# A change to a kernel

A Trainium2 kernel in raw Bass. Each change is traced through the code before it is run; then its result is given, and at the end why.

## The inputs

From the reference program:

~~~python
D_MODEL = 2048
BATCH = 1
SEQ = 256
DEPTH = 2
HEAD_DIM = 128
N_HEADS = D_MODEL // HEAD_DIM
BLOCK = 128
GRID_W = 64
ROW_WIN = 8
COL_WIN = 16
A_HEADS = N_HEADS // 2
B_HEADS = N_HEADS // 2
DIFF_QK_DIM = HEAD_DIM // 2
LAMBDA_INIT = 0.2
C_HEADS = N_HEADS // 2
C_PATTERNS = ((128, 1), (512, 4), (2048, 16))
C_GROUPS = len(C_PATTERNS)
D_HEADS = N_HEADS // 2
D_KV_HEADS = D_HEADS // 4
D_HALF_WINDOW = 128
ROPE_THETA = 500000.0
ROPE_FRACTION = 4
RMS_EPS = 1e-6
NEG_INF = -1e30
EVEN_IN_WIDTHS = (
    A_HEADS * HEAD_DIM, A_HEADS * HEAD_DIM, A_HEADS * HEAD_DIM, A_HEADS * HEAD_DIM,
    B_HEADS * 2 * DIFF_QK_DIM, B_HEADS * 2 * DIFF_QK_DIM, B_HEADS * HEAD_DIM, B_HEADS * HEAD_DIM,
)
EVEN_OUT = A_HEADS * HEAD_DIM + B_HEADS * HEAD_DIM
ODD_OUT = C_HEADS * HEAD_DIM + D_HEADS * HEAD_DIM
kernel_name = "hybrid_natten_diff_dilated_swa_encoder"
_drawn_inputs = setup_inputs
def setup_inputs(seed: int = 0) -> dict:
    key = jax.random.key(seed)
    ks = jax.random.split(key, 16)
    d = D_MODEL
    def nrm(k, shape, scale):
        return jax.random.normal(k, shape, jnp.float32) * scale
    even_in = sum(EVEN_IN_WIDTHS)
    odd_in = sum(ODD_IN_WIDTHS)
    return {
        "x": nrm(ks[0], (BATCH, SEQ, D_MODEL), 1.0),
        "l0_pre_g": 1.0 + nrm(ks[1], (d,), 0.05),
        "l0_w_in": nrm(ks[2], (d, even_in), d ** -0.5),
        "l0_rpb": nrm(ks[3], (A_HEADS, 2 * ROW_WIN - 1, 2 * COL_WIN - 1), 0.5),
        "l0_lam_q1": nrm(ks[4], (DIFF_QK_DIM,), 0.1),
        "l0_lam_k1": nrm(ks[5], (DIFF_QK_DIM,), 0.1),
        "l0_lam_q2": nrm(ks[6], (DIFF_QK_DIM,), 0.1),
        "l0_lam_k2": nrm(ks[7], (DIFF_QK_DIM,), 0.1),
        "l0_subln_g": 1.0 + nrm(ks[8], (HEAD_DIM,), 0.05),
        "l0_w_out": nrm(ks[9], (EVEN_OUT, d), EVEN_OUT ** -0.5),
        "l0_post_g": 1.0 + nrm(ks[10], (d,), 0.05),
        "l1_pre_g": 1.0 + nrm(ks[11], (d,), 0.05),
        "l1_w_in": nrm(ks[12], (d, odd_in), d ** -0.5),
        "l1_sink": nrm(ks[13], (D_HEADS,), 1.0),
        "l1_w_out": nrm(ks[14], (ODD_OUT, d), ODD_OUT ** -0.5),
        "l1_post_g": 1.0 + nrm(ks[15], (d,), 0.05),
    }
def setup_inputs(seed=0):
    import zlib
    import numpy as np
    out = dict(_drawn_inputs(seed))
    spreads = {}
    factors = {'l1_sink': 8.0}
    for name, (base, spread) in spreads.items():
        noise = np.random.default_rng([zlib.crc32(name.encode()), seed]).standard_normal(out[name].shape)
        drawn = base * np.exp(spread * noise) if base else spread * noise
        out[name] = jnp.asarray(drawn.astype(out[name].dtype))
    for name, factor in factors.items():
        out[name] = (out[name] * factor).astype(out[name].dtype)
    return out
~~~

## The kernel

This version passes the check below. Parts that the changes do not touch are left out, as marked.

~~~python
from contextlib import ExitStack
import numpy as np
import concourse.bass as bass
from concourse import mybir
ALU = mybir.AluOpType
ACT = mybir.ActivationFunctionType
AX_X = mybir.AxisListType.X
F32 = mybir.dt.float32
F32R = mybir.dt.float32r
P = 128
SEQ = 256
D_MODEL = 2048
NT = SEQ // P
KT = D_MODEL // P
NB = 512
CK = 4
CHUNKS = KT // CK
HEAD = 128
UH = NB // HEAD
# ... lines 20 to 22 left out
ROOT = (6, 5)
# ... lines 24 to 27 left out
QUAD = 32
QUADS = P // QUAD
# ... lines 30 to 43 left out
BODIES = (5, 8)
# ... lines 45 to 50 left out
GATE_SLOTS = (0, 1, 3, 5)
# ... lines 52 to 61 left out
PARTS = ((0, 0), (0, 1), (1, 0))
# ... lines 63 to 69 left out
class Unit:
    def __init__(self, kind, layer, body, index, step=0, mask=None):
        self.kind, self.layer, self.mask = kind, layer, mask
        self.step = step
        self.body = body + step
        self.index = index + step
        self.heads = 8 if kind == "D" else UH
        self.by_blocks = kind in ("A", "W", "G")
    def head(self, j):
        return CREDIT + UH * self.index + j
    def plain(self, j):
        return UH * self.index + j - (2 * UH if self.layer else 0)
    def diff(self, j):
        return UH * self.index + j - 2 * UH
    def at(self, j):
        return 5 + 2 * j if self.kind == "D" else 5 + 4 * j if self.kind == "B" else 4 + 4 * j
# ... lines 86 to 89 left out
ATTENTION = [
    ("A", 0, 1, 0, 1, None), ("A", 0, 2, 1, 1, None), ("B", 0, 3, 2, 1, None), ("B", 0, 4, 3, 1, None),
    ("W", 1, 1, 4, 2, "mask_w"), ("G", 1, 3, 6, 2, "mask_g1"), ("G", 1, 5, 8, 2, "mask_g2"),
    ("D", 1, 7, 10, 1, "mask_d"),
]
def build(nc, weights, x_turned, x_perm, consts, identity, pre_g, post_g, rpb, lam, subln, sink, out):
    with ExitStack() as ctx:
        def sb(name, shape, dt=F32):
            return ctx.enter_context(nc.sbuf_tensor(name, shape, dt))
# ... lines 99 to 101 left out
        raw = sb("raw", [P, RAW, CK * NB])
        w_hi = sb("w_hi", [P, SPLIT, CK * NB], F32R)
        w_lo = sb("w_lo", [P, SPLIT, CK * NB], F32R)
        act_hi = sb("act_hi", [P, KT, SEQ], F32R)
# ... lines 106 to 112 stand in the diff
            pass
        with nc.sbuf_tensor("q_hi", [P, 2, NT * UH, P], F32R) as q_hi:
            pass
        with nc.sbuf_tensor("mix_blocks", [P, 2, QUADS, CK, NT, QUAD], F32) as mix_blocks:
            pass
        sb("q_room", [P, NT * UH, P], F32R)
        k_hi = sb("k_hi", [P, QUADS, NT * UH * QUAD], F32R)
        with nc.sbuf_tensor("qk_raw", [P, QUADS, 2, NT * UH * QUAD], F32) as qk_raw:
            pass
        with nc.sbuf_tensor("mix_raw", [P, 2, QUADS, CK, NT, QUAD], F32) as mix_raw:
            pass
        qk_low = sb("qk_low", [P, QUADS, 2, NT * UH * QUAD], F32R)
        k_lo = qk_low[:, :, 1, :]
# ... lines 126 to 128 left out
        with nc.sbuf_tensor("lamv", [P, 4, 64], F32) as lamv, nc.sbuf_tensor("lamp", [P, 2, 64], F32) as lamp:
            pass
        p_blocks = sb("p_blocks", [P, 2 * SEQ])
        p_moved = nc.dram_tensor("p_moved", (UH, QUADS, QUADS, QUAD, NT * NT * QUAD), F32).ap()
        with nc.sbuf_tensor("shared_k", [P, 2, 2 * SEQ], F32R) as shared_k:
# ... lines 134 to 137 left out
        with nc.sbuf_tensor("q_lo", [P, 2, NT * UH, P], F32R) as q_lo:
# ... lines 139 to 176 left out
        squares = [unit[:, blk, :, :].rearrange("p t n -> p (t n)") for blk in range(3)] + [
            unit_out[:, :, :].rearrange("p t n -> p (t n)")]
        by_row = scores[:, :, :].rearrange("p a n -> p (a n)")[:, 0:3 * SEQ].rearrange("p (b n) -> p b n", n=SEQ)
        bias_in = mix[:, :, :].rearrange("p t n -> p (t n)")
        bias_a = resid[:, :, :].rearrange("p t n -> p (t n)")
        raw_by_tile = mix_raw[:, :, :, :, :, :].rearrange("p s a k t n -> p s (a k t n)").rearrange(
            "p s (k t a n) -> p s k t a n", k=CK, t=NT, n=QUAD)
# ... lines 184 to 186 left out
        blocks = postg[:, :].rearrange("p (j b n) -> p j b n", j=QUADS, b=2)
# ... lines 188 to 191 left out
        names = ("ident_in consts_in preg_in vecs_in resid_in postg_in out_sent "
                 "x_hi half_hi half_lo first_hi first_lo warm_in ones_in row_sums row_full hi_ready lo_ready chunk_used tile_done proj_ready roped rope_a "
                 "mix_turned sp_moved1 sp_moved0 pool_moved1 pool_moved0 turn_full turn_hi turn_taken qk_turned qk_in qk_hi qk_ready k_full k_split k_ready g_ready "
                 "s_full masked maxed negm_ready probs_ready sink_ready "
# ... lines 196 to 204 stand in the diff
        w_first = [sem(f"w_first{kt}") for kt in range(2)]
        x_in = {h: sem(f"x_in{h}") for h in range(2, 2 * CHUNKS)}
        x_new = [sem(f"x_new{t}") for t in range(NT)]
        landed = [sem(f"landed{i}") for i in range(RAW)]
# ... lines 209 to 211 left out
        def loops(eng, layer):
            yield None, 0, 0
            for kind, lay, body, index, count, mask in ATTENTION:
                if lay != layer:
                    continue
                if count == 1:
                    yield Unit(kind, lay, body, index, 0, mask), body, 0
                else:
                    with eng.Fori(0, count) as i:
                        yield Unit(kind, lay, body, index, i, mask), body, i
        def keys_of(src, j):
            return src.rearrange("p a (t h c) -> p t h a c", t=NT, h=UH)[:, :, j, :, :]
        def by_quads(dst):
            return dst.rearrange("p n (a c) -> p a n c", a=QUADS)
        def raw_quads(blk, rows=slice(0, P)):
            return qk_raw[rows, :, blk, :].rearrange("p a (n c) -> p a n c", c=QUAD)
        def turned_next(layer, u):
            first, end = (0, UNITS[0]) if layer == 0 else (UNITS[0], UNITS[1])
            at = first if u is None else u.index + 1
            return None if u is not None and (u.kind == "D" or layer == 0 and at == end) else at
        def turns(f):
            return f - 1
        def raw_rows(c):
            return mix_raw[:, c % 2, :, :, :, :].rearrange("p a k t n -> p (k t) a n")
        def in_rows(c, dst):
            return dst[:, c * CK:(c + 1) * CK, :].rearrange("p k (t a n) -> p (k t) a n", t=NT, n=QUAD)
# ... lines 238 to 243 stand in the diff
            for done in ("sp_moved", "pool_moved"):
                eng.wait_ge(S[f"{done}{c % 2}"], MOVE_DMAS * ((1 + c % 2) * layer + (c + 1) // 2))
        def move_mix(eng, layer, c, groups, done):
            eng.wait_ge(S["mix_turned"], 3 * layer + c)
            for a in groups:
                for q in range(QUADS):
                    rows = slice(q * QUAD, (q + 1) * QUAD)
                    dst = raw_by_tile[rows, c % 2, :, :, a, :] if layer == 0 else mix_raw[rows, c % 2, a, :, :, :]
                    eng.dma_start(dst, mix_blocks[a * QUAD:(a + 1) * QUAD, c % 2, q, :, :, :]).then_inc(S[f"{done}{c % 2}"], 16)
        block = ctx.enter_context(nc.Block())
        @block.sync
        def _(sp):
            def load_x(h):
                sp.dma_start(xT[:, 2 * h:2 * h + 2, :], x_turned[:, 2 * h:2 * h + 2, :]).then_inc(x_in[h], 16)
            for n, cols in enumerate(PIECES):
# ... lines 259 to 276 left out
            def gather(index):
                sp.wait_ge(S["qk_turned"], index + 1)
                for a in range(QUADS):
                    for j in range(QUADS):
                        sp.dma_start(qk_raw[j * QUAD:(j + 1) * QUAD, a, :, :], blocks[a * QUAD:(a + 1) * QUAD, j, :, :]).then_inc(
                            S["qk_in"], 16)
            def move_probs(u, j):
                n = (NT if u.kind == "G" else NT * NT) * QUAD
                sp.wait_ge(S["probs_turned"], u.head(j) + 1)
                sp.dma_start(p_moved[j, :, :, :, 0:n].rearrange("j a k n -> (a k) j n"),
                             p_blocks[:, 0:QUADS * n].rearrange("p (j n) -> p j n", j=QUADS)).then_inc(S["p_out"], 16)
# ... lines 288 to 315 left out
        def _(pool):
# ... lines 317 to 324 left out
            for half in range(2):
                src = bass.AP(rpb.tensor, (7 - 2 - half) * RPB_C + 15 - (GRID_W - 1),
                              [[1, GRID_W], [RPB_R * RPB_C, 8], [1, BIAS_RUN]])
                pool.dma_start(bias_in[half * 64:half * 64 + 64, 0:8 * BIAS_RUN].rearrange("p (h n) -> p h n", h=8),
                               src).then_inc(S["bias_in"], 16)
            def rotate(u, k, blk, cols, group):
# ... lines 331 to 333 left out
                v = unit[:, blk, :, 0:cols].rearrange("p t (g c) -> p t g c", c=group)
# ... lines 335 to 339 left out
                idx = (slice(None),) * 3
                first, second, whole = idx + (slice(0, h),), idx + (slice(h, width),), idx + (slice(0, width),)
                count = 2 * (u.index - 2) + k
                pool.tensor_tensor(rc, v[whole], cos.to_broadcast(shape), ALU.mult).then_inc(S["rope_a"], 1)
# ... lines 344 to 348 left out
                pool.tensor_tensor(v[whole], rc, rs, ALU.add).then_inc(S["roped"], 1)
            pool.wait_ge(S["consts_in"], 16)
            for layer in range(2):
                for u, _, _ in loops(pool, layer):
                    if u is None or u.kind == "A":
                        continue
                    turns = ((0, NB), (1, NB), (2, 2 * HEAD)) if u.kind == "D" else ((0, NB), (1, NB))
                    for k, (blk, cols) in enumerate(turns):
                        pool.wait_ge(S["proj_ready"], PROJ0[layer] + 3 * u.body - 2 + k)
                        pool.wait_ge(S["roped"], CREDIT + 2 * (u.index - 2) + k)
# ... lines 359 to 366 stand in the diff
                    pool.wait_ge(S["map1_full"], 2 * UH)
                    for t in range(NT):
                        pool.dma_start(resid[:, t, :], x_perm[t * P:(t + 1) * P, :]).then_inc(S["resid_in"], 16)
                else:
                    pool.wait_ge(S["masked"], UH * 10)
# ... lines 372 to 375 left out
        def _(pe):
            def products(g, buf, places, tiles, first, done=None, lower=None):
# ... lines 378 to 382 left out
                elif places[0] == (0, 0):
# ... lines 384 to 386 left out
                for n, (kk, t, a, w) in enumerate(terms):
# ... lines 388 to 401 left out
            def first_products(half):
                pair = (2 * half, 2 * half + 1)
                for kt in pair:
                    pe.wait_ge(S["x_hi"], kt + 1)
                    for w, part in ((w_hi, "hi"), (w_lo, "lo")):
                        if kt < CK - 1:
                            pe.wait_ge(S["first_" + part], kt + 1)
                        else:
                            pe.wait_ge(S[part + "_ready"], 1)
# ... lines 411 to 443 left out
            def turn_mix(layer, k):
                if k == 0:
                    pe.wait_ge(S["gate_done"], 4 * layer + 1)
                turn(16 * layer + 8 + k,
                     [mix[:, t, kt * P:(kt + 1) * P] for kt in (2 * k, 2 * k + 1) for t in range(NT)])
            def turn_shared_k(u):
                pe.wait_ge(S["roped"], CREDIT + 2 * (u.index - 2) + 3)
# ... lines 451 to 454 left out
            def score(u, j):
                if u.kind == "G":
                    pe.wait_ge(S["g_ready"], u.index - 5)
                elif u.kind == "D":
                    pe.wait_ge(S["qk_ready"], 2 * split_units(u) + j // UH + 1)
                    pe.wait_ge(S["k_ready"], 1)
                else:
                    pe.wait_ge(S["qk_ready"], 2 * split_units(u) + 2)
                if j > 0:
                    pe.wait_ge(S["masked"], u.plain(j))
                for t in range(NT):
                    mine = t * UH + j % UH
                    if u.kind == "G":
                        cols = slice(t * P, (t + 1) * P)
                        m = nc.tensor.matmul(Y[:, cols].rearrange("p (a c) -> p a c", a=QUADS), g_q[:, mine, :],
                                             keys_of(qk_raw[:, :, 1, :], j)[:, t, :, :], start=True, stop=True)
                        continue
                    cols = slice(t * SEQ, (t + 1) * SEQ)
                    for n, (a, b) in enumerate(PARTS):
                        mine_part = (q_hi, q_lo)[a][:, j // UH, mine, :]
                        if u.kind == "D":
                            m = nc.tensor.matmul(Y[:, cols], mine_part,
                                                 shared_k[:, b, j // UH * SEQ:(j // UH + 1) * SEQ],
                                                 start=(n == 0), stop=(n == len(PARTS) - 1))
                        else:
                            m = nc.tensor.matmul(Y[:, cols].rearrange("p (t a c) -> p t a c", t=NT, a=QUADS),
                                                 mine_part, keys_of((k_hi[:, :, :], k_lo)[b], j),
# ... lines 482 to 499 stand in the diff
                pe.wait_ge(S["probs_ready"], u.head(j) + 1)
                if j > 0:
                    pe.wait_ge(S["o_taken"], u.head(j))
                for t in range(NT):
# ... lines 504 to 507 left out
            def weigh(u, j):
# ... lines 509 to 511 left out
                col = 2 * HEAD + (j // UH) * HEAD if u.kind == "D" else j * HEAD
                for t in range(NT):
                    if u.kind == "G":
# ... lines 515 to 521 left out
            def attention(u, h):
                if u is None:
                    return
                if u.kind == "D" and h == 4:
# ... lines 526 to 528 left out
                for j in u.stages(h, 0):
                    if u.kind == "B":
# ... lines 531 to 533 left out
                if u.kind == "B":
# ... lines 535 to 540 left out
            for layer in range(2):
                if layer == 1:
                    turn_x(1)
                for u, b, i in loops(pe, layer):
                    for h in range(2 * BODY):
                        s, half = divmod(h, 2)
                        blk, c = divmod(s, CHUNKS)
                        if u is None and h < 8:
                            if layer == 1 and 1 <= h <= 6:
                                turn_x(h + 1)
# ... lines 551 to 557 stand in the diff
                                pe.wait_ge(S["proj_ready"], PROJ0[layer] + 3 * (b + i) + blk - 2)
                            elif layer == 1:
                                pe.wait_ge(S["y_scaled"], (3, 4, 2)[blk])
                        if layer == 0 and u is None and s == 0:
                            first_products(half)
                        elif layer == 0 and u is None and s < CHUNKS:
                            half_chunk(s, s % SPLIT, half, acc[0], c * CK, lower=h + 1)
                        elif u is None and s < CHUNKS:
                            c, t = START[h]
                            tile_chunk(CHUNK0[1] + c, (CHUNK0[1] + c) % SPLIT, t, acc[0], c * CK, lower=16 + h + 1)
                        else:
                            half_chunk(CHUNK0[layer] + BODY * (b + i) + s, (CHUNK0[layer] + s) % SPLIT, half,
                                       acc[blk], c * CK)
                B = BODIES[layer]
                g0 = CHUNK0[layer] + BODY * B
                for s in range(CHUNKS + len(OUT_ORDER) - 2):
                    n, c = (-1, s) if s < CHUNKS else OUT_ORDER[s - CHUNKS]
                    tiles = acc[0 if n < 0 else OUT_SET[n]]
                    for half in range(2):
# ... lines 577 to 580 left out
                        if half == 0 and c == 0:
                            if n < 3:
                                pe.wait_ge(S["proj_ready"], PROJ0[layer] + 3 * B + n - 1)
# ... lines 584 to 596 left out
        def _(act):
            def split_hi(at, i=0):
                if at >= ALL_CHUNKS:
                    return
                if at in HALVED:
                    for sem_in, cols, done in zip((half_in[at], landed[at]), HALVES, ("half_hi", "hi_ready")):
# ... lines 603 to 605 left out
                        nc.scalar.activation(w_hi[:, at % SPLIT, cols], raw[:, at, cols], ACT.Copy).then_inc(S[done], 1)
# ... lines 607 to 610 left out
                nc.scalar.activation(w_hi[:, at % SPLIT, :], raw[:, at % RAW, :], ACT.Copy).then_inc(S["hi_ready"], 1)
            def take(chunks, blk, dst):
                act.wait_ge(S["chunk_used"], chunks)
                for t in range(NT):
                    m = nc.scalar.activation(dst[:, t, :], acc[blk][t][:, :], ACT.Copy, scale=pre_r[:, t:t + 1])
                m.then_inc(S["proj_ready"], 1)
            def exps(u, j):
# ... lines 618 to 620 left out
                if j == 0:
                    act.wait_ge(S["unit_done"], CREDIT + u.index)
                    act.wait_ge(S["probs_turned"], u.head(0))
                w = P if u.kind == "G" else SEQ
# ... lines 625 to 629 left out
                if u.kind == "D":
# ... lines 631 to 636 left out
                    m = nc.scalar.activation(scores[:, c, t * SEQ:(t + 1) * SEQ], bank[1 - c][:, t * SEQ:(t + 1) * SEQ],
                                             ACT.Exp, bias=bneg[:, c, t:t + 1], scale=SCALE_B,
                                             accum_out=bsum[:, c, t:t + 1])
                m.then_inc(S[f"map{c}_exp"], 1)
# ... lines 641 to 651 stand in the diff
                else:
                    nc.scalar.activation(by_quads(q_hi[:, 0, :, :]), raw_quads(0), ACT.Copy).then_inc(S["qk_hi"], 1)
                if u.kind == "D":
                    nc.scalar.activation(by_quads(q_hi[:, 1, :, :]), raw_quads(1), ACT.Copy).then_inc(S["qk_hi"], 1)
                else:
                    nc.scalar.activation(k_hi[:, :, :], qk_raw[:, :, 1, :], ACT.Copy).then_inc(S["qk_hi"], 1)
            def order_pT(u, j):
                act.wait_ge(S["p_in"], 16 * QUADS * u.plain(j) + 16 * QUADS)
                act.wait_ge(S["o_full"], u.head(j))
                n = NT if u.kind == "G" else NT * NT
                nc.scalar.activation(pT[:, 0:n * P].rearrange("p (n a c) -> p a n c", a=QUADS, c=QUAD),
                                     probs[:, j % 2, 0:n * P].rearrange("p (a n c) -> p a n c", a=QUADS, c=QUAD),
                                     ACT.Copy).then_inc(S["pt_ready"], 1)
            def attention(u, h):
                if u is None:
                    return
# ... lines 668 to 674 stand in the diff
                    act.wait_ge(S["unit_done"], CREDIT + u.index)
                    nc.scalar.activation(shared_k[:, 0, :], X[:, :], ACT.Copy).then_inc(S["k_split"], 1)
                if u.kind == "B":
                    for j in u.stages(h, 4):
                        act.wait_ge(S["o_full"], u.head(j) + 1)
                        act.wait_ge(S["o_squared"], CREDIT + u.diff(j))
                        if j == 0:
                            act.wait_ge(S["unit_done"], CREDIT + u.index)
# ... lines 683 to 692 left out
                if u.kind == "G" and h == 2 * BODY - 1:
                    act.wait_ge(S["m_diff"], u.index - 5)
                    nc.scalar.activation(wexp[:, :, :], dexp[:, :, :], ACT.Exp).then_inc(S["m_exp"], 1)
            def turned(f, layer):
                if f < 8:
                    act.wait_ge(x_in[f], 16)
                    for kt in (2 * f, 2 * f + 1):
                        m = nc.scalar.activation(act_hi[:, kt, :], xT[:, kt, :], ACT.Copy, scale=preg[:, 0, kt:kt + 1])
# ... lines 701 to 729 left out
            def squares_of_turned(half):
# ... lines 731 to 736 left out
                m.then_inc(S["pre_sq"], 1)
            def squares_of_new(t):
                if t == 0:
                    act.wait_ge(S["gate_done"], CHUNKS)
                    for tile in range(NT):
                        act.wait_ge(x_new[tile], OUT_BLOCKS)
                if t == 1:
                    act.wait_ge(S["pre_sq"], NT + 1)
# ... lines 745 to 747 left out
                m.then_inc(S["pre_sq"], 1)
# ... lines 749 to 756 left out
            for kt in range(CK):
                act.wait_ge(x_first[min(kt, 2)], 16)
                nc.scalar.activation(act_hi[:, kt, :], xT[:, kt, :], ACT.Copy, scale=preg[:, 0, kt:kt + 1]).then_inc(
                    S["x_hi"], 1)
                act.wait_ge((w_first + landed)[min(kt, 2)], 16)
                nc.scalar.activation(w_hi[:, 0, kt * NB:(kt + 1) * NB], raw[:, 0, kt * NB:(kt + 1) * NB], ACT.Copy).then_inc(
                    S["first_hi" if kt < CK - 1 else "hi_ready"], 1)
            for layer in range(2):
# ... lines 765 to 768 left out
                for u, b, i in loops(act, layer):
                    for s in range(BODY):
                        takes = ({ROOT[layer] + 1: 0, max(ROOT[layer] + 2, 2 * CHUNKS): 1} if u is None else
                                 {0: 2, CHUNKS: 0, 2 * CHUNKS: 1})
                        if s in takes:
                            blk = takes[s]
                            if u is None and blk == 0:
                                act.wait_ge(S["pre_rdy"], layer + 1)
                            if u is not None and s == 0:
                                act.wait_ge(S["o_full"], u.head(0))
                            if u is not None and s > 0:
                                act.wait_ge(S["qk_turned"], u.index + 1)
# ... lines 781 to 791 left out
                        if layer == 0 and u is None and s == 10:
                            act.wait_ge(S["lam_s"], 1)
                            nc.scalar.activation(lame[:, :], lams[:, :], ACT.Exp).then_inc(S["lam_e"], 1)
# ... lines 795 to 798 left out
                        if u is None and s == ROOT[layer]:
                            act.wait_ge(S["pre_var"], layer + 1)
                            nc.scalar.activation(std[:, :], var[:, :], ACT.Sqrt).then_inc(S["pre_std"], 1)
# ... lines 802 to 813 left out
                for s in range(CHUNKS + len(OUT_ORDER)):
                    if s == 0:
                        act.wait_ge(S["o_full"], CREDIT + HEADS[layer])
                        take(g0, 2, unit[:, 2, :, :])
                        if layer == 0:
                            act.wait_ge(S["rs_v"], 1)
                            nc.scalar.activation(bstd[:, :], row_sum[:, 16:32], ACT.Sqrt).then_inc(S["rs_s"], 1)
# ... lines 821 to 834 left out
                    if s in GATE_SLOTS:
# ... lines 836 to 838 left out
                        else:
                            act.wait_ge(S["gate_u"], CHUNKS * layer + c)
# ... lines 841 to 843 left out
                        nc.scalar.activation(scores_flat, src, ACT.Tanh, scale=0.5).then_inc(S["tanh_done"], 1)
# ... lines 845 to 851 left out
        def _(dve):
            def split_lo(at, i=0):
                if at >= ALL_CHUNKS:
                    return
                if at in HALVED:
                    for ready, count, cols, done in zip(("half_hi", "hi_ready"), (at, at + 1), HALVES, ("half_lo", "lo_ready")):
                        dve.wait_ge(S[ready], count)
                        nc.vector.tensor_tensor(w_lo[:, at % SPLIT, cols], raw[:, at, cols],
                                                w_hi[:, at % SPLIT, cols].bitcast(F32), ALU.subtract).then_inc(S[done], 1)
                    return
                dve.wait_ge(S["hi_ready"], at + BODY * i + 1)
                nc.vector.tensor_tensor(w_lo[:, at % SPLIT, :], raw[:, at % RAW, :],
                                        w_hi[:, at % SPLIT, :].bitcast(F32), ALU.subtract).then_inc(S["lo_ready"], 1)
            def turned(f, layer):
# ... lines 866 to 872 left out
                if 16 <= f < 24:
                    c, t = START[f - 16]
                    tile = slice(t * P, (t + 1) * P)
                    for kk in range(CK):
                        kt = c * CK + kk
                        m = nc.vector.scalar_tensor_tensor(act_lo[:, kt, tile], bank[f % 2][:, kk * P:(kk + 1) * P],
                                                           preg[:, 1, kt:kt + 1], act_hi[:, kt, tile].bitcast(F32),
                                                           ALU.mult, ALU.subtract)
                    m.then_inc(S["turn_taken"], 1)
                    return
                for n in range(2):
                    kt = 2 * (f % 8) + n
                    src, hi, lo = bank[f % 2][:, n * SEQ:(n + 1) * SEQ], act_hi[:, kt, :].bitcast(F32), act_lo[:, kt, :]
                    if layer == 0:
                        m = nc.vector.tensor_tensor(lo.rearrange("p (c b a) -> p c b a", c=4, b=4),
                                                    src.rearrange("p (a b c) -> p c b a", b=4, c=4),
                                                    hi.rearrange("p (c b a) -> p c b a", c=4, b=4), ALU.subtract)
                    else:
                        m = nc.vector.tensor_tensor(lo, src, hi, ALU.subtract)
                m.then_inc(S["turn_taken"], 1)
            def turn_qk(layer, index):
                if layer == 0 and index < 2:
                    dve.wait_ge(S["proj_ready"], PROJ0[0] + 3 * index + 2)
                else:
                    dve.wait_ge(S["roped"], CREDIT + 2 * (index - 2) + 2)
                for blk in range(2):
# ... lines 899 to 913 stand in the diff
                        m = nc.vector.tensor_tensor(k_lo, qk_raw[:, :, 1, :], k_hi[:, :, :].bitcast(F32), ALU.subtract)
                    m.then_inc(S["qk_ready"], 1)
            def mask_and_max(u, j):
                w = P if u.kind == "G" else SEQ
                dve.wait_ge(S["s_full"], u.plain(j) + 1)
                if u.kind == "A" and j == 0:
                    dve.wait_ge(S["bias_rdy"], UH)
                dve.wait_ge(S["probs_ready"], u.head(j) - 1 if j else u.head(0))
                dst = scores[:, j % 2, 0:NT * w]
                if u.kind == "G":
# ... lines 924 to 926 left out
                else:
                    if u.kind == "A":
                        add = bias_a[:, bass.ds((UH * u.index + j) * NT * SEQ, NT * SEQ)]
# ... lines 930 to 933 left out
                two = slice(2 * j, 2 * j + 2)
# ... lines 935 to 937 left out
                if u.kind == "D":
# ... lines 939 to 972 left out
            def turn_by_blocks(u, j):
# ... lines 974 to 977 left out
                nc.vector.transpose(p_blocks[:, 0:n * P].rearrange("p (j n c) -> p j n c", j=QUADS, c=QUAD),
                                    probs[:, j % 2, 0:n * P].rearrange("p (n j c) -> p j n c", j=QUADS, c=QUAD)).then_inc(
# ... lines 980 to 997 left out
            def close(u):
# ... lines 999 to 1008 left out
                else:
                    n = u.index - 6
# ... lines 1011 to 1014 left out
                    nc.vector.tensor_tensor(dexp[:, 0, :], newneg[:, :], old_neg, ALU.subtract)
                    nc.vector.tensor_tensor(dexp[:, 1, :], newneg[:, :], negm[:, 0:8], ALU.subtract).then_inc(S["m_diff"], 1)
# ... lines 1017 to 1021 left out
                    dve.wait_ge(S["o_taken"], u.head(UH))
                    for t in range(NT):
                        old = mix[:, t, bass.ds(NB * u.step, NB)].rearrange("p (h d) -> p h d", h=UH)
                        new = unit_out[:, t, :].rearrange("p (h d) -> p h d", h=UH)
                        w = [wexp[:, k, :].rearrange("p (h t) -> p t h", t=NT)[:, t, :].unsqueeze(2).to_broadcast([P, UH, HEAD])
# ... lines 1027 to 1032 left out
                    dve.wait_ge(S["m_scaled"], n + 1)
                    for t in range(NT):
                        old = mix[:, t, bass.ds(NB * u.step, NB)]
                        m = nc.vector.tensor_tensor(old, old, unit_out[:, t, :], ALU.add)
                    m.then_inc(S["unit_done"], 1)
# ... lines 1038 to 1044 stand in the diff
                    nc.vector.tensor_tensor(shared_k[:, 1, :], X[:, :], shared_k[:, 0, :].bitcast(F32), ALU.subtract).then_inc(
                        S["k_ready"], 1)
                for j in u.stages(h, u.weighed()):
                    take_out(u, j)
                if u.kind == "B":
# ... lines 1050 to 1066 left out
            def gate(layer, c):
                n = CHUNKS * layer + c
                src = unit_out_flat if c == 3 else unit[:, c, :, :].rearrange("p t n -> p (t n)")
                dve.wait_ge(S["tanh_done"], n + 1)
                if n:
                    dve.wait_ge(S["gate_done"], n)
                nc.vector.scalar_tensor_tensor(probs_flat, scores_flat, 1.0, src, ALU.add, ALU.mult).then_inc(S["gate_u"], 1)
                dve.wait_ge(S["gate_u"], n + 1)
                if (layer, c) in RS_WAITS:
                    dve.wait_ge(S["rs_rdy"], RS_WAITS[layer, c])
# ... lines 1077 to 1082 left out
                m.then_inc(S["gate_done"], 1)
            def turn_mix_blocks(layer, c):
                dve.wait_ge(S["gate_done"], CHUNKS * layer + c + 1)
                if c == 3:
                    wait_moved(dve, layer, 1)
                for t in range(NT):
                    m = nc.vector.transpose(mix_blocks[:, c % 2, :, :, t, :],
                                            mix[:, t, c * NB:(c + 1) * NB].rearrange("p (k q n) -> p q k n", q=QUADS, n=QUAD))
                m.then_inc(S["mix_turned"], 1)
# ... lines 1092 to 1123 left out
            def sum_rows(half):
                dve.wait_ge(S["pre_sq"], half + 1)
# ... lines 1126 to 1131 left out
            def small_things():
                dve.wait_ge(S["vecs_in"], 16 * 3)
                lv = lamv[:, :, :].rearrange("p (a b) n -> p a b n", a=2)
                nc.vector.tensor_tensor(lamp[:, :, :], lv[:, :, 0, :], lv[:, :, 1, :], ALU.mult).then_inc(S["lam_p"], 1)
                dve.wait_ge(S["lam_p"], 1)
                nc.vector.reduce_sum(lams[:, :], lamp[:, :, :], AX_X).then_inc(S["lam_s"], 1)
                nc.vector.tensor_scalar(negsink[:, :], sinkb[:, :], -1.0, None, ALU.mult)
                dve.wait_ge(S["lam_e"], 1)
# ... lines 1140 to 1143 left out
            for kt in range(CK):
                cols = slice(kt * NB, (kt + 1) * NB)
                dve.wait_ge(S["first_hi" if kt < CK - 1 else "hi_ready"], kt + 1 if kt < CK - 1 else 1)
                nc.vector.tensor_tensor(w_lo[:, 0, cols], raw[:, 0, cols], w_hi[:, 0, cols].bitcast(F32),
                                        ALU.subtract).then_inc(S["first_lo" if kt < CK - 1 else "lo_ready"], 1)
# ... lines 1149 to 1153 left out
            for layer in range(2):
# ... lines 1155 to 1159 left out
                for u, b, i in loops(dve, layer):
                    for s in range(BODY):
# ... lines 1162 to 1169 left out
                        if u is None and s == ROOT[layer]:
# ... lines 1171 to 1173 left out
                            else:
                                dve.wait_ge(S["pre_sq"], NT + 2)
                                nc.vector.reduce_sum(ss[:, :], pre_ss[:, :, 0:2], AX_X).then_inc(S["pre_sum"], 1)
                                dve.wait_ge(S["pre_sum"], 1)
                                total = ss[:, :]
                            nc.vector.tensor_scalar(var[:, :], total, 1.0 / D_MODEL, EPS, ALU.mult,
                                                    ALU.add).then_inc(S["pre_var"], 1)
                        if u is not None and u.kind != "D":
                            attention(u, 2 * s + 1)
                        if u is None and s == ROOT[layer] + 1:
                            dve.wait_ge(S["pre_std"], layer + 1)
                            nc.vector.reciprocal(pre_r[:, :], std[:, :]).then_inc(S["pre_rdy"], 1)
# ... lines 1186 to 1194 left out
                        if layer == 0 and u is None and s >= BODY - UH:
                            pair = s - (BODY - UH)
                            dve.wait_ge(S["bias_in"], 16 * 2)
# ... lines 1198 to 1206 left out
                            m.then_inc(S["bias_rdy"], 1)
                g0 = CHUNK0[layer] + BODY * BODIES[layer]
                for s in range(CHUNKS + len(OUT_ORDER)):
                    if s == 0:
# ... lines 1211 to 1217 left out
                        m.then_inc(S["rs_v"], 1)
                        dve.wait_ge(S["rs_v"], layer + 1)
                        nc.vector.reciprocal(row_scale[:, 0:n], row_sum[:, 0:n]).then_inc(S["rs_rdy"], 1)
                    if s == 2 and layer == 0:
                        dve.wait_ge(S["rs_s"], 1)
                        nc.vector.reciprocal(row_scale[:, 16:32], bstd[:, :]).then_inc(S["rs_rdy"], 1)
                    if s in OUT_SLOTS:
                        n = OUT_SLOTS.index(s)
# ... lines 1226 to 1236 left out
                        turned(16 * layer + 8, layer)
                        turned(16 * layer + 9, layer)
                    if s in SPLIT_SLOTS:
                        mix_lo(layer, SPLIT_SLOTS.index(s) + 1)
# ... lines 1241 to 1250 stand in the diff
                new_x(layer, 1, (0, 1) if layer == 0 else range(OUT_BLOCKS))
def constants():
    f = np.float32
    p = np.arange(P)
# ... lines 1255 to 1267 left out
    for layer, (half, order) in enumerate(((8, np.arange(SEQ)), (16, tok))):
# ... lines 1269 to 1293 left out
def kernel(**inputs):
# ... lines 1295 to 1298 left out
    rows = x["x"].reshape(SEQ, D_MODEL)
# ... lines 1300 to 1322 left out
~~~

## The check

Each version is built for the chip and then run in the instruction-level simulator with its race detector on. The run must end, and the outputs must be finite and agree with the reference within bounds. A version can fail by a data race, a semaphore race, a deadlock, NaN or inf, wrong values, a read of memory that it has not written, or a refusal by the build. The simulator fills memory that was never written with NaN and refuses most reads of bytes that still belong to an earlier tile.

## Change 1, to the kernel above

~~~diff
--- before.py
+++ after.py
@@ -106,7 +106,7 @@
         act_lo = sb("act_lo", [P, KT, SEQ], F32R)
         unit = sb("unit", [P, 3, NT, NB])
         mix = sb("mix", [P, NT, D_MODEL])
-        with nc.sbuf_tensor("split_q", [P, 2, 2, NT * UH, P], F32R) as split_q:
+        with nc.sbuf_tensor("both_k", [P, 2, 2, QUADS, NT * UH * QUAD], F32R) as both_k:
             pass
         resid = sb("resid", [P, NT, D_MODEL])
         with nc.sbuf_tensor("g_q", [P, NT * UH, P], F32) as g_q:
@@ -196,9 +196,9 @@
                  "map0_full map1_full map0_max map1_max map0_neg map1_neg map0_exp map1_exp b_inv b_w b_scaled "
                  "probs_turned p_out p_in pt_ready o_full o_squared o_taken unit_done "
                  "m_new m_diff m_exp m_wsum m_scaled "
-                 "pre_sq pre_sum pre_var pre_std pre_rdy lam_p lam_s lam_e bias_in bias_rdy "
+                 "pre_sq pre_sum pre_var pre_std pre_rdy other_zero lam_p lam_s lam_e bias_in bias_rdy "
                  "y_sq y_scaled y_sum y_var y_std y_rdy "
-                 "rs_v rs_s rs_rdy tanh_done gate_u gate_done q_zeroed").split()
+                 "rs_v rs_s rs_rdy tanh_done gate_u gate_done").split()
         S = {n: sem(n) for n in names}
         x_first = [sem(f"x_first{kt}") for kt in range(CK - 1)]
         half_in = {c: sem(f"half_in{c}") for c in HALVED}
@@ -238,6 +238,8 @@
         def in_token_order(c, dst, k):
             src = raw_by_tile[:, c % 2, k, :, :, :].rearrange("p t a (h b n) -> p n b (t a h)", h=2, b=4)
             return src, dst[:, c * CK + k, :].rearrange("p (n b r) -> p n b r", n=4, b=4)
+        def hi_count(u):
+            return 2 * split_units(u) + (0 if u.kind == "A" else 2 * (u.index - 2) if u.kind == "B" else 4)
         def split_units(u):
             return u.index - 4 if u.kind == "D" else u.index
         def wait_moved(eng, layer, c):
@@ -359,8 +361,9 @@
                         rotate(u, k, blk, cols, HEAD // 2 if layer == 0 else HEAD)
                     if layer == 0 and u.index == 2:
                         pool.wait_ge(S["masked"], 2 * UH)
-                        pool.memset(split_q[:, :, :, :, :].rearrange("p c b a n -> p (c b a n)").bitcast(F32), 0.0).then_inc(
-                            S["q_zeroed"], 1)
+                        for c in range(2):
+                            m = pool.memset(both_k[:, c, 1, :, :].rearrange("p a n -> p (a n)").bitcast(F32), 0.0)
+                        m.then_inc(S["other_zero"], 1)
                 if layer == 0:
                     pool.wait_ge(S["qk_in"], QK_DMAS * UNITS[0])
                     pool.dma_start(postg[:, :], post_g[0].partition_broadcast(P)).then_inc(S["postg_in"], 16)
@@ -482,18 +485,18 @@
                                                  start=(n == 0), stop=(n == len(PARTS) - 1))
                 m.then_inc(S["s_full"], 1)
             def score_map(u, j, c):
+                pe.wait_ge(S["qk_ready"], 2 * split_units(u) + c + 1)
                 if c == 0:
-                    pe.wait_ge(S["qk_ready"], 2 * split_units(u) + 2)
                     if j > 0:
                         pe.wait_ge(S["map0_exp"], u.diff(j))
                 else:
                     if j > 0:
                         pe.wait_ge(S["o_taken"], u.head(j))
                 for t in range(NT):
-                    for n, (a, b) in enumerate(PARTS):
+                    for part in range(2):
                         m = nc.tensor.matmul((Y, X)[c][:, t * SEQ:(t + 1) * SEQ].rearrange("p (t a c) -> p t a c", t=NT, a=QUADS),
-                                             split_q[:, c, a, t * UH + j, :],
-                                             keys_of((k_hi[:, :, :], k_lo)[b], j), start=(n == 0), stop=(n == len(PARTS) - 1))
+                                             q_hi[:, c, t * UH + j, :], keys_of(both_k[:, c, part, :, :], j),
+                                             start=(part == 0), stop=(part == 1))
                 m.then_inc(S[f"map{c}_full"], 1)
             def turn_probs(u, j):
                 p = probs[:, j % 2, :]
@@ -551,7 +554,7 @@
                             if layer == 1 or h >= 2:
                                 pe.wait_ge(S["turn_hi"], turns(16 * layer + h))
                         attention(u, h)
-                        if layer == 0 and u is None and h == 2 * ROOT[0]:
+                        if layer == 0 and u is None and h == 2 * ROOT[0] + 1:
                             sum_over_rows()
                         if c == 0 and half == 0:
                             if u is not None:
@@ -641,11 +644,12 @@
             def split_qk_hi(u):
                 act.wait_ge(S["qk_in"], QK_DMAS * u.index + QK_DMAS)
                 if u.kind == "B":
-                    act.wait_ge(S["q_zeroed"], 1)
                     for c in range(2):
-                        rows = slice(64 * c, 64 * c + 64)
-                        m = nc.scalar.activation(by_quads(split_q[rows, c, 0, :, :]), raw_quads(0, rows), ACT.Copy)
-                    m.then_inc(S["qk_hi"], 1)
+                        mine, other = (slice(64 * r, 64 * r + 64) for r in (c, 1 - c))
+                        nc.scalar.activation(by_quads(q_hi[mine, c, :, :]), raw_quads(0, mine), ACT.Copy).then_inc(S["qk_hi"], 1)
+                        nc.scalar.activation(both_k[other, c, 0, :, :], qk_raw[mine, :, 1, :], ACT.Copy)
+                        nc.scalar.activation(both_k[mine, c, 0, :, :], qk_raw[mine, :, 1, :], ACT.Copy).then_inc(S["qk_hi"], 1)
+                    return
                 elif u.kind == "G":
                     nc.scalar.activation(by_quads(g_q[:, :, :]), raw_quads(0), ACT.Copy).then_inc(S["g_ready"], 1)
                     return
@@ -668,7 +672,7 @@
                 if u.by_blocks:
                     for j in u.stages(h, 6):
                         order_pT(u, j)
-                if h == 2:
+                if h == (3 if u.kind == "B" else 2):
                     split_qk_hi(u)
                 if h == 4 and u.kind == "D":
                     act.wait_ge(S["k_full"], 1)
@@ -899,15 +903,19 @@
                     m = nc.vector.transpose(blocks[:, :, blk, :].rearrange("p j (n c) -> p j n c", c=QUAD),
                                             unit[:, blk, :, :].rearrange("p t (h j c) -> p j (t h) c", j=QUADS, c=QUAD))
                 m.then_inc(S["qk_turned"], 1)
+            def split_both_lo(u, c):
+                mine, other = (slice(64 * r, 64 * r + 64) for r in (c, 1 - c))
+                dve.wait_ge(S["qk_hi"], hi_count(u) + 2 * c + 1)
+                nc.vector.tensor_tensor(by_quads(q_hi[other, c, :, :]), raw_quads(0, mine),
+                                        by_quads(q_hi[mine, c, :, :].bitcast(F32)), ALU.subtract)
+                dve.wait_ge(S["qk_hi"], hi_count(u) + 2 * c + 2)
+                dve.wait_ge(S["other_zero"], 1)
+                nc.vector.tensor_tensor(both_k[mine, c, 1, :, :], qk_raw[mine, :, 1, :],
+                                        both_k[mine, c, 0, :, :].bitcast(F32), ALU.subtract).then_inc(S["qk_ready"], 1)
             def split_qk_lo(u):
                 for blk in range(2):
-                    dve.wait_ge(S["qk_hi"], 2 * split_units(u) + blk + 1)
-                    if u.kind == "B" and blk == 0:
-                        for c in range(2):
-                            rows = slice(64 * c, 64 * c + 64)
-                            m = nc.vector.tensor_tensor(by_quads(split_q[rows, c, 1, :, :]), raw_quads(0, rows),
-                                                        by_quads(split_q[rows, c, 0, :, :].bitcast(F32)), ALU.subtract)
-                    elif blk == 0 or u.kind == "D":
+                    dve.wait_ge(S["qk_hi"], hi_count(u) + blk + 1)
+                    if blk == 0 or u.kind == "D":
                         m = nc.vector.tensor_tensor(by_quads(q_lo[:, blk, :, :]), raw_quads(blk),
                                                     by_quads(q_hi[:, blk, :, :].bitcast(F32)), ALU.subtract)
                     else:
@@ -1038,7 +1046,10 @@
             def attention(u, h):
                 if u is None:
                     return
-                if h == 3 and u.kind != "G":
+                if u.kind == "B" and h == 4:
+                    split_both_lo(u, 0)
+                    split_both_lo(u, 1)
+                if h == 3 and u.kind not in ("B", "G"):
                     split_qk_lo(u)
                 if h == 4 and u.kind == "D":
                     dve.wait_ge(S["k_split"], 1)
@@ -1241,10 +1252,12 @@
                     if s in GATE_SLOTS:
                         c = GATE_SLOTS.index(s)
                         gate(layer, c)
-                        if c > 0:
+                        if c > 1:
                             turn_mix_blocks(layer, c)
                     if s < CHUNKS + len(OUT_ORDER):
                         split_lo(g0 + s + 2)
+                    if s == GATE_SLOTS[1]:
+                        turn_mix_blocks(layer, 1)
                 if layer == 0:
                     turned(16, 1)
                 post_norm(layer, 1)
~~~

### Trace

1. The hunks, in order.
- `split_q` becomes `both_k` `[P, 2, 2, QUADS, NT*UH*QUAD]`, still sharing its address with `resid`.
- Semaphore `q_zeroed` goes and `other_zero` comes.
- `hi_count(u)` is new; it gives bases for `qk_hi`.
- The Pool memset now covers only `both_k[:, c, 1]`.
- `score_map` waits `qk_ready` per map and issues two matmuls per tile, from `q_hi[:, c]` and `both_k[:, c, part]`.
- `sum_over_rows` moves from h = 12 to h = 13.
- ScalarE's B split writes `q_hi` and `both_k`, with four `qk_hi` increments, at h = 3.
- VectorE's B split becomes `split_both_lo`, at h = 4.
- `turn_mix_blocks(layer, 1)` moves behind `split_lo` in the same slot.

2. Space. `split_q` held 2·2·8·128 = 4096 words, `both_k` holds 2·2·4·256 = 4096, and `resid` holds 2·2048 = 4096. Nothing grows, and `q_hi` existed already.

3. Arithmetic, for c = 0, mine = rows 0..63, other = 64..127. `q_hi[mine]` is q high and `q_hi[other]` is q low. `both_k[.., 0]` holds k high in both halves. `both_k[mine, .., 1]` is k low and `[other, .., 1]` is zero. Part 0 sums qh·kh + ql·kh, and part 1 sums qh·kl + 0. These are exactly the products of `PARTS` (0,0), (1,0), (0,1). For c = 1 the rows swap, and `q_hi[:, 1]` with `both_k[:, 1]` serve. The column `t * UH + j` and `keys_of` match the layouts written by `by_quads` and by the plain key copy.

4. Are the operands legal? VectorE's two inputs, `raw_quads(0, mine)` and `q_hi[mine]`, start in one quadrant, and so do `qk_raw[mine]` and `both_k[mine]`. The two-input hang rule in the Trainium skill's VectorE page is therefore not met. Only the output starts 64 partitions away. The ScalarE copy into `both_k[other]` likewise has 64 partitions from starts 0 or 64. The Trainium skill does not say that an output must share its input's partitions. The memset has 1024 contiguous words per c, in SBUF.

5. Do `qk_hi` counts agree? A units 0 and 1 give 2 each: 4. Unit 2: `hi_count` = 4 + 0, so waits are 5, 6, 7, 8, and four increments reach 8. Unit 3: 6 + 2 = 8, waits 9..12. W at index 4: 8 + 4 = 12, first waits 13 and 14. W at 5: base 14. G returns without touching `qk_hi`. D: split_units = 6, base 16, and the two W units have made 12 + 4 = 16. All increments are ScalarE's, in one queue.

6. `qk_ready`: each `split_both_lo` increments once, so two per B unit as before. Unit 2 waits 5 for map 0 and 6 for map 1; unit 3 waits 7 and 8. D's 2·6 + j//UH + 1 begins at 13, with six splitting units giving 12 before it. The counts hold.

7. The copy into `both_k[other, c, 0]` carries no increment. Does the matmul see it? The next ScalarE instruction, into `both_k[mine, c, 0]`, increments, and the Trainium skill's PSUM page calls ScalarE's queue strict FIFO. VectorE waits `hi_count + 2c + 2` before its increment, which PE waits on. Closed.

8. The removed `q_zeroed` wait also kept ScalarE from writing the bias in `resid` while A still read it. Is that order lost? ScalarE at s == 0 of unit 2 executes `act.wait_ge(S["o_full"], u.head(0))`, covering every output of A unit 1. Those follow `probs_ready`, whose probabilities derive from the masked scores that read `bias_a`. ScalarE's copies at h = 3 therefore follow the last bias read. The memset keeps its own `masked >= 2 * UH`, and it touches part 1 only, which ScalarE never writes.

9. Zeros. VectorE waits `other_zero` before overwriting `both_k[mine, c, 1]`, so memset and low halves are ordered, and PE sees the zeros through `qk_ready`. In unit 3 the other halves are still zero, since only mine halves are rewritten. The memset waits on masks that VectorE issued in the previous body, so no cycle arises. The reload of `resid` waits `map1_full` 2·UH = 8, the last B score.

10. `q_hi` is 8 KiB over `q_room` plus `k_hi`, so `q_hi[:, 1]` lies on `k_hi`. Does B destroy a live `k_hi`? A unit 1's scores end before the `o_full` of step 8, and B no longer reads `k_hi`. W rewrites it after the layer's attention. `mix_blocks` also lies there; VectorE writes it after taking the last B outputs, behind PE's map reads in PE's order. For unit 3 the same `o_full` wait covers unit 2's reads of `q_hi` and `both_k`.

11. `qk_raw` shares bytes with `qk_low`, but B no longer writes `k_lo`, so the keys stay raw for both maps. May the next gather come before VectorE's later h = 4 reads? Gather needs `qk_turned` for the next unit, from VectorE later in the same body: its projections are taken at s = 4 and s = 8. ScalarE's reads are covered because VectorE waited their `qk_hi`.

12. Is `attention(u, 4)` reached on VectorE for B? The printed line calls the odd h, and lines 1162 to 1169 are left out. D needs h == 4 in the same function, so an even call stands there. Its condition for B is unprinted, so no fault rests on it. ScalarE's odd h is used by B's `stages(h, 4)` at 9 + 4j. PE's first B score, around h = 5, waits `qk_ready`, so a later split only delays it.

13. `sum_over_rows` at h = 13 sits in s = 6, and VectorE and ScalarE use its result at s = ROOT = 6. PE reaches h = 13 after chunk 6's first half, whose weights the split-ahead supplies before s = 6 if layer 0 keeps the printed tail's `+ 2`. Its body is left out. No printed wait makes PE need something from after the row sum.

14. `turn_mix_blocks(layer, 1)` at s = GATE_SLOTS[1] = 1 still precedes c = 2 at s = 3 and c = 3 at s = 5, so `mix_turned` counts 3·layer + c stay right. `split_lo(g0 + 3)` in front needs `hi_ready` for a chunk whose buffers are released by gate chunks n = -1, which read no turned mix. No cycle shows.

15. Weighing: products, counts, aliases and removed waits all close. The riskiest new access is ScalarE's write into `both_k` over the bias without `q_zeroed`; `act.wait_ge(S["o_full"], u.head(0))` closes it. Residual doubt lies in the shifted-partition outputs and the unprinted call positions. The forecast is a pass.

Verdict before the run: it passes the check (chance of passing: 83 in 100).

### Result

The version passed the check. It also gave the right result on a Trainium2 chip.

## Why change 1 passed

A near version failed with a data race:

~~~text
RaceCondition: Serialization hazard (Pool instruction with Q7 core 4 writing SBUF partitions 64-79 then Pool instruction with Q7 core 0 writing SBUF partitions 64-79): the earlier instruction is Pool instruction #27 and engine Pool is only synchronized with Pool instructions through #26 when the current instruction issues; two Q7 cores both reading, or both writing, the same 16 SBUF partitions at the same time can corrupt data and hang the Pool engine (seen on trn2 hardware). Make the Pool engine wait for the earlier instruction's completion before it issues the current one.
Earlier instruction:
[cut]
~~~

From that version to this one:

~~~diff
--- before.py
+++ after.py
@@ -363,6 +363,5 @@
                         pool.wait_ge(S["masked"], 2 * UH)
                         for c in range(2):
-                            other = slice(64 * (1 - c), 64 * (1 - c) + 64)
-                            m = pool.memset(both_k[other, c, 1, :, :].rearrange("p a n -> p (a n)").bitcast(F32), 0.0)
+                            m = pool.memset(both_k[:, c, 1, :, :].rearrange("p a n -> p (a n)").bitcast(F32), 0.0)
                         m.then_inc(S["other_zero"], 1)
                 if layer == 0:
@@ -488,5 +487,4 @@
             def score_map(u, j, c):
                 pe.wait_ge(S["qk_ready"], 2 * split_units(u) + c + 1)
-                pe.wait_ge(S["other_zero"], 1)
                 if c == 0:
                     if j > 0:
@@ -912,4 +910,5 @@
                                         by_quads(q_hi[mine, c, :, :].bitcast(F32)), ALU.subtract)
                 dve.wait_ge(S["qk_hi"], hi_count(u) + 2 * c + 2)
+                dve.wait_ge(S["other_zero"], 1)
                 nc.vector.tensor_tensor(both_k[mine, c, 1, :, :], qk_raw[mine, :, 1, :],
                                         both_k[mine, c, 0, :, :].bitcast(F32), ALU.subtract).then_inc(S["qk_ready"], 1)
~~~

The tightest place is the Pool memset after `rotate`. The rule, from the near version's message and settled for trn2, is that two Q7 cores must not write the same 16 partitions at once. Cores are counted from the operand's start partition. In the near version `both_k[other, c, 1, :, :]` for c = 0 starts at partition 64, so core 0 takes 64-79. The earlier instruction, #27, was a full-height one starting at 0, where core 4 takes 64-79. It is likely the last add of `rotate`, since its writes of whole tiles come just before; the message does not name it. The Pool engine was synchronized only through #26. `pool.wait_ge(S["masked"], 2 * UH)` orders VectorE, not that add.

`pool.memset(both_k[:, c, 1, :, :]...)` starts at 0 and spans all partitions, so every core keeps its own 16 and runs its own work in sequence. Its price is that the memset also zeroes the half where VectorE puts k low. `dve.wait_ge(S["other_zero"], 1)`, placed before that subtract, keeps the zeros from landing on finished low halves. PE sees both through `qk_ready`. That second race was not run.

The trace in hindsight. Step 9 decided most: it ordered the memset, the low halves and the matmul by `other_zero` and `qk_ready`. The trace never asked which Q7 core serves which partitions, so the risk the near run shows was left open; the full-height operand closes it unnoticed. Steps 12, 13 and 14 leaned on left-out lines: the even-h call, the `sum_over_rows` body and the chunk supply. The pass settles for the simulator that these end, and that the outputs shifted by 64 partitions are accepted; the chip run also gave the right result.

To carry over. When a Pool write is narrowed to a partition slice, compare its start partition with the neighbouring Pool instructions, because the core for a partition is counted from that start. When it is widened instead, check that every later writer of the extra rows waits for it, and that it waits for the earlier uses of those rows.
